# A change to a kernel

A Trainium2 kernel in Tile. Each change is traced through the code before it is run; then its result is given, and at the end why.

## The inputs

From the reference program:

~~~python
D_MODEL = 1024
BATCH = 1
SEQ = 2048
DEPTH = 1
DEC_BATCH = 8
DEC_SEQ = 4
PAST_LEN = 16384
PAGE_SIZE = 128
HEAD_DIM = 64
MIX_WIDTH = D_MODEL
GROUP_WIDTH = MIX_WIDTH // 4
H_A = GROUP_WIDTH // HEAD_DIM
DK_A = HEAD_DIM
DV_A = HEAD_DIM
H_B = GROUP_WIDTH // HEAD_DIM
P_B = HEAD_DIM
N_B = 64
G_B = 2
H_C = GROUP_WIDTH // HEAD_DIM
DK_C = HEAD_DIM
DV_C = HEAD_DIM
H_D = GROUP_WIDTH // HEAD_DIM
DK_D = HEAD_DIM
DV_D = HEAD_DIM
CONV_K = 4
CHUNK = 64
D_FF = 4 * D_MODEL
EPS = 1e-6
NEG = -1e30
DEEPNORM_ALPHA = (2 * DEPTH) ** 0.25
DEEPNORM_BETA = (8 * DEPTH) ** -0.25
QK_A = H_A * DK_A
W_A = H_A * DV_A
CONV_A_CH = 2 * QK_A + W_A
W_B = H_B * P_B
CONV_B_CH = W_B + 2 * G_B * N_B
QK_C = H_C * DK_C
W_C = H_C * DV_C
QK_D = H_D * DK_D
W_D = H_D * DV_D
MIX_OUT = W_A + W_B + W_C + W_D
IN_SIZES = (CONV_A_CH, W_A, H_A, H_A,
            W_B, CONV_B_CH, H_B,
            QK_C, QK_C, W_C, W_C,
            QK_D, QK_D, W_D, W_D, H_D, H_D)
IN_DIM = sum(IN_SIZES)
~~~

The reference program's inputs, by name, type and shape:

~~~text
x_prompt: float32 [1, 2048, 1024]
x_sample: float32 [8, 4, 1024]
state_a_conv: float32 [1, 8, 3, 768]
state_a_ssm: float32 [1, 8, 4, 64, 64]
state_b_conv: float32 [1, 8, 3, 512]
state_b_ssm: float32 [1, 8, 4, 64, 64]
state_c_ssm: float32 [1, 8, 4, 64, 64]
state_d_cmem: float32 [1, 8, 4, 64, 64]
state_d_nvec: float32 [1, 8, 4, 64]
state_d_mstab: float32 [1, 8, 4]
emb_ln_g: float32 [1024]
emb_ln_b: float32 [1024]
lb_logits_c: float32 [1, 256]
w_in: float32 [1, 1024, 3860]
conv_a_w: float32 [1, 4, 768]
conv_a_b: float32 [1, 768]
a_log_a: float32 [1, 4]
dt_bias_a: float32 [1, 4]
norm_a_g: float32 [1, 256]
conv_b_w: float32 [1, 4, 512]
conv_b_b: float32 [1, 512]
a_log_b: float32 [1, 4]
dt_bias_b: float32 [1, 4]
d_skip_b: float32 [1, 4]
norm_b_g: float32 [1, 256]
norm_c_g: float32 [1, 256]
i_bias_d: float32 [1, 4]
f_bias_d: float32 [1, 4]
norm_d_g: float32 [1, 256]
w_out: float32 [1, 1024, 1024]
ln1_g: float32 [1, 1024]
ln1_b: float32 [1, 1024]
w_up: float32 [1, 1024, 4096]
w_down: float32 [1, 4096, 1024]
ln2_g: float32 [1, 1024]
ln2_b: float32 [1, 1024]
~~~

## The kernel

This version passes the check below. Parts that the changes do not touch are left out, as marked.

~~~python
from collections import deque
from contextlib import ExitStack
import numpy as np
import concourse.bass as bass
import concourse.tile as tile
from concourse import mybir
from concourse._compat import with_exitstack
F32 = mybir.dt.float32
F32R = mybir.dt.float32r
I32 = mybir.dt.int32
U32 = mybir.dt.uint32
AF = mybir.ActivationFunctionType
ALU = mybir.AluOpType
AX = mybir.AxisListType
PSUM = bass.MemoryType.PSUM
DRAM = bass.MemoryType.DRAM
D = 1024
NB = 4
TB = 512
ND = 32
NTM = TB + ND
CPB = TB // 128
FFB = 8
EPS = 1e-6
ALPHA = 2.0 ** 0.25
NEG = -1e30
BIG = 1e30
FDEC = 2
DECB = 2
LN2_POOL = 1.0
LN2_PACE = 1.0
NG = 48
NBUF = 2
SPARE = 13
EARLY_P = 6
EARLY_W = 3
SLACK = 0.03
SLACK_E = -0.3
BACK = 2.0
LATE_W = 5.0
LATE_U = 3.0
LN1_PACE = 0.1
W0_AT = 29
PUNITS = ([("rows", "", 0, 0)] + [("copy", "C", i, i) for i in range(2)] + [("copy", "C", i, 6 + i) for i in range(2)]
# ... lines 45 to 48 left out
NPU = len(PUNITS)
PCOL = {}
def _pcols():
    n = 0
    for name, k in (("cAw", 24), ("cAb", 6), ("cBw", 16), ("cBb", 4), ("nA", 2), ("nB", 2), ("nC", 2), ("nD", 2),
                    ("dsk", 2), ("lbl", 2), ("eg", 8), ("eb", 8), ("l1g", 8), ("l1b", 8),
                    ("gbias", 1), ("alog", 1), ("ibias", 1)):
        PCOL[name] = n
        n += k
    return n
NPAR = _pcols()
CCOL = {}
def _ccols():
    n = 0
    for name, k in (("ident", 128), ("cmask", 128), ("nlm1", 128), ("lmt", 2 * 64), ("bd32", 128), ("id32", 32), ("lmc", 6 * 64),
                    ("bones", 128), ("ones", 128), ("hsel", 2), ("sgn", 1), ("dmask", 32), ("rmask", 32),
                    ("mb", 128), ("mj", 8)):
        CCOL[name] = n
        n += k
    return n
NCON = _ccols()
# ... lines 70 to 72 left out
    def put(name, a, rows=128):
        c[:rows, CCOL[name]:CCOL[name] + a.shape[1]] = a
# ... lines 75 to 105 left out
    def __init__(self, gen):
        self.gen = gen
        self.ready = 0.0
        self.base = 0.0
        self.last = None
        self.end = 0.0
        self.full = 0.0
class _Run:
    def __init__(self):
        self.evac = []
        self.streams = {}
        self.clock = {"pe": 0.0, "act": 0.0, "dve": 0.0, "pool": 0.0, "dma": 0.0}
        self.main = _Task(None)
        self.cur = self.main
        self.moved = False
        self.held = {"dve": deque(), "pool": deque()}
    def add(self, name, gen):
        self.streams.setdefault(name, deque()).append(_Task(gen))
    def start(self, gen):
        g = _Task(gen)
        g.ready = self.clock["pe"] + 0.2
        if self._adv(g):
            self.evac.append(g)
    def _adv(self, g):
# ... lines 130 to 140 left out
        finally:
            self.cur = old
            self.moved = self.moved or g.last is not None
    def shared(self, eng, t0, dur):
        other = self.held["pool" if eng == "dve" else "dve"]
        while other and other[0][1] < self.clock["pe"] - 30.0:
            other.popleft()
        for a, e in other:
            if a < t0 + (0.05 if eng == "dve" else 0.0) and t0 < e:
                t0 = e
        self.held[eng].append((t0, t0 + dur))
        return t0
    def cost(self, eng, dur, lat, pair=False):
        g, c = self.cur, self.clock
        t0 = c[eng]
        if g is not self.main:
            t0 = max(t0, g.base)
            if g.last is not None:
                t0 = max(t0, g.end - (lat if g.last == eng else 0.0) + (0.1 if g.last == eng and eng in ("dve", "pool") else 0.0))
        elif eng != "pe":
            t0 = max(t0, c["pe"])
        if pair:
            t0 = self.shared(eng, t0, dur)
        c[eng] = t0 + dur
        if g is not self.main:
            g.last = eng
            g.end = max(t0 + dur + lat, g.end)
            g.ready = max(g.ready, g.end)
    def sync(self):
        m = max(self.clock.values())
        for k in self.clock:
            self.clock[k] = m
    def hold(self, us):
        g = self.cur
        g.ready = max(g.ready, self.clock["pe"]) + us
    def pace(self, us):
        g = self.cur
        g.full = max(g.full, g.ready)
        g.ready = g.end = self.clock["pe"] + us
    def join(self):
        g = self.cur
        g.ready = max(g.ready, g.full)
    def tick(self, fast=False):
        self.moved = False
        def ok(g, slack):
            return fast or g.ready <= self.clock["pe"] + slack
        live, self.evac = self.evac, []
        keep = [g for g in live if not ok(g, SLACK_E) or self._adv(g)]
        self.evac = keep + self.evac
        for q in self.streams.values():
            c = self.clock
            if not fast and max(c["dve"], c["act"]) > c["pe"] + BACK:
                break
            if q and ok(q[0], SLACK) and not self._adv(q[0]):
                q.popleft()
    def until(self, cond):
        n = 0
        while not cond():
            self.tick()
            if not self.moved:
                t = [g.ready for g in self.evac] + [q[0].ready for q in self.streams.values() if q]
                self.clock["pe"] = max([self.clock["pe"] + 0.05] + ([min(t)] if t else []))
            n += 1
            assert n < 20000
class _Eng:
    def __init__(self, run, name, eng, cost):
        self.__dict__.update(_run=run, _name=name, _eng=eng, _cost=cost)
    def __getattr__(self, fn):
        f = getattr(self._eng, fn)
        def call(*a, **k):
            r = f(*a, **k)
            out = k["out"] if "out" in k else a[0]
            n = 1
            for x in out.shape[1:]:
                n *= x
            self._run.cost(self._name, self._cost(fn, n, out, k), 0.22 if self._name == "pe" else 0.15, _pair(self._name, fn, a, k))
            return r
        return call
def _pe_cost(fn, n, out, k):
    if fn == "transpose":
        return 0.109
    if k["lhsT"].dtype == F32R:
        return 0.0065 + n * 0.0004375
    return 2 * max(n * 0.00084, 0.0042 + k["lhsT"].shape[-1] * 0.00084)
class _Lazy:
    def __init__(self, run, parts, n):
        self.run, self.parts, self.n = run, parts, n
    def __len__(self):
        return self.n
    def __getitem__(self, k):
        self.run.until(lambda: k in self.parts)
        return self.parts[k]
def _ptrs(k, names):
    return sum(1 for x in names if not isinstance(k.get(x, 0.0), (int, float, type(None))))
def _sb(x):
    return x.space == bass.MemoryType.SB
def _pair(eng, fn, a, k):
    if eng == "pool":
        return fn != "memset"
    if eng != "dve":
        return False
    if fn in ("tensor_tensor", "scalar_tensor_tensor"):
        return _sb(k["in0"]) and _sb(k["in1"])
    if fn == "tensor_tensor_scan":
        return True
    if fn == "tensor_scalar":
        return _sb(k["in0"]) and _sb(k["out"])
    if fn == "tensor_copy":
        return _sb(a[0]) and _sb(a[1])
    return False
def _dve_cost(fn, n, out, k):
    if fn in ("bn_stats", "tensor_reduce"):
        n = 1
        for x in k["in_"].shape[1:]:
            n *= x
    per = {"reciprocal": 0.00625, "tensor_tensor_scan": 0.00195, "tensor_copy": 0.00053}.get(fn, 0.00106)
    if fn == "tensor_scalar" and _sb(k["in0"]):
        per = 0.00053
    if fn == "bn_aggr":
        return 0.13
    return 0.06 + n * per + 0.06 * _ptrs(k, ("scalar", "scalar1", "scalar2"))
def _act_cost(fn, n, out, k):
    return 0.09 + n * 0.0008 + 0.08 * _ptrs(k, ("scale", "bias"))
def _pool_cost(fn, n, out, k):
    return 0.25 + n * {"tensor_tensor": 0.00214, "tensor_scalar": 0.0012, "tensor_copy": 0.0036}.get(fn, 0.001)
def _stagger(gens, gap):
    live, todo, n = [], deque(gens), 0
    while live or todo:
        if todo and n % gap == 0:
            live.append(todo.popleft())
        nxt = []
        for g in live:
            try:
                next(g)
                nxt.append(g)
            except StopIteration:
                pass
        live = nxt
# ... lines 279 to 281 left out
def kernel_body(ctx: ExitStack, tc: tile.TileContext, t):
    nc = tc.nc
    R = _Run()
    cst = ctx.enter_context(tc.tile_pool(name="cst", bufs=1))
    sb1 = ctx.enter_context(tc.tile_pool(name="sb1", bufs=1))
    sb2 = ctx.enter_context(tc.tile_pool(name="sb2", bufs=2))
    sb3 = ctx.enter_context(tc.tile_pool(name="sb3", bufs=3))
    gp = ctx.enter_context(tc.tile_pool(name="gp", bufs=NG))
    sb4 = ctx.enter_context(tc.tile_pool(name="sb4", bufs=4))
    nbp = ctx.enter_context(tc.tile_pool(name="nbp", bufs=NBUF))
    a2p = ctx.enter_context(tc.tile_pool(name="a2p", bufs=6))
    a1p = ctx.enter_context(tc.tile_pool(name="a1p", bufs=7))
    b2p = ctx.enter_context(tc.tile_pool(name="b2p", bufs=3))
    b1p = ctx.enter_context(tc.tile_pool(name="b1p", bufs=12))
    psd = ctx.enter_context(tc.tile_pool(name="psd", bufs=4, space=PSUM))
    psa = ctx.enter_context(tc.tile_pool(name="psa", bufs=2, space=PSUM))
    psb = ctx.enter_context(tc.tile_pool(name="psb", bufs=2, space=PSUM))
    drp = ctx.enter_context(tc.tile_pool(name="drp", bufs=1, space=DRAM))
    V = _Eng(R, "dve", nc.vector, _dve_cost)
    S = _Eng(R, "act", nc.scalar, _act_cost)
    G = _Eng(R, "pool", nc.gpsimd, _pool_cost)
    T = _Eng(R, "pe", nc.tensor, _pe_cost)
    mult, add, sub = ALU.mult, ALU.add, ALU.subtract
    vmax, vmin = ALU.max, ALU.min
    def dma(out, in_):
        nc.sync.dma_start(out=out, in_=in_)
        R.cost("dma", 0.55, 2.5)
    def A(out, in_, func, scale=1.0, bias=0.0):
        S.activation(out=out, in_=in_, func=func, scale=scale, bias=bias)
    def ln(out, in_, scale=1.0, bias=0.0):
        A(out, in_, AF.Ln, scale, bias)
    def ex(out, in_, scale=1.0, bias=0.0):
        A(out, in_, AF.Exp, scale, bias)
    def cp(out, in_, scale=1.0):
        A(out, in_, AF.Copy if scale == 1.0 else AF.Identity, scale)
    def tt(out, a, b, op, eng=None):
        (eng or V).tensor_tensor(out=out, in0=a, in1=b, op=op)
    def ts(out, a, s1, op0, s2=None, op1=None, eng=None):
        if op1 is None:
            (eng or V).tensor_scalar(out=out, in0=a, scalar1=s1, scalar2=None, op0=op0)
        else:
            (eng or V).tensor_scalar(out=out, in0=a, scalar1=s1, scalar2=s2, op0=op0, op1=op1)
    def stt(out, a, s, b, op0, op1):
        V.scalar_tensor_tensor(out=out, in0=a, scalar=s, in1=b, op0=op0, op1=op1)
    def tvp(n, late=0.0):
        now = max(R.clock["pe"], R.cur.ready)
        v = max(R.clock["dve"], now) + _dve_cost("tensor_tensor", n, None, {})
        g = max(R.clock["pool"], now) + _pool_cost("tensor_tensor", n, None, {})
        return G if g < max(v, R.clock["pe"] + late) else V
    def cpv(out, in_, n, late=0.0):
        now = max(R.clock["pe"], R.cur.ready)
        if max(R.clock["act"], now) + _act_cost("", n, None, {}) <= max(max(R.clock["dve"], now) + _dve_cost("tensor_copy", n, None, {}), R.clock["pe"] + late):
            cp(out, in_)
        else:
            V.tensor_copy(out, in_)
    def bcf(ap, n):
        a = ap.unsqueeze(len(ap.shape))
        return a.to_broadcast(list(ap.shape) + [n])
    def bc1(ap, n):
        a = ap.unsqueeze(1)
        return a.to_broadcast([ap.shape[0], n] + list(ap.shape[1:]))
    def mm(out, lhsT, rhs, start=True, stop=True):
        T.matmul(out, lhsT=lhsT, rhs=rhs, start=start, stop=stop)
    def g2(dt=F32):
        return gp.tile([128, NTM], dt, tag="g", name="g")
    def _sub(pool, tag, width):
        def f(*shape):
            n = 1
            for x in shape:
                n *= x
            x = pool.tile([128, width], F32, tag=tag, name=tag)[:, 0:n]
            if len(shape) == 2:
                x = x.rearrange("p (a b) -> p a b", a=shape[0])
            elif len(shape) == 3:
                x = x.rearrange("p (a b c) -> p a b c", a=shape[0], b=shape[1])
            return x
        return f
# ... lines 359 to 364 left out
    con = cst.tile([128, NCON], F32, name="con")
    par = cst.tile([128, NPAR], F32, name="par")
    lng = cst.tile([128, D], F32, name="lng")
    lnb = cst.tile([128, D], F32, name="lnb")
    def C(name, n, off=0, rows=128):
        return con[0:rows, CCOL[name] + off:CCOL[name] + off + n]
    def PR(name, i=0, rows=128):
        return par[0:rows, PCOL[name] + i:PCOL[name] + i + 1]
# ... lines 373 to 375 left out
    def tr(out, in_, k=128):
        T.transpose(out=out, in_=in_, identity=con[0:k, CCOL["ident"]:CCOL["ident"] + k])
    kzA = cst.tile([128, 4, 128], F32, name="kzA")
    kzD = cst.tile([128, 4, 128], F32, name="kzD")
    x32 = cst.tile([128, 4, 32], F32, name="x32")
    SA = cst.tile([128, 2, 2, 64], F32, name="SA")
    SB = cst.tile([128, 2, 2, 64], F32, name="SB")
    SC = cst.tile([128, 2, 2, 64], F32, name="SC")
    SD = cst.tile([128, 2, 2, 65], F32, name="SD")
    for z in (kzA, kzD, SA, SB, SC, SD):
        G.memset(z, 0.0)
    haloA = [cst.tile([128, 3], F32, name=f"haloA{i}") for i in range(6)]
    haloB = [cst.tile([128, 3], F32, name=f"haloB{i}") for i in range(4)]
    for z in haloA + haloB:
        G.memset(z, 0.0)
    epsT = cst.tile([128, 1], F32, name="epsT")
    G.memset(epsT, EPS)
    gb = cst.tile([16, 1], F32, name="gb")
    negA = cst.tile([16, 1], F32, name="negA")
    m0 = cst.tile([16, 8], F32, name="m0")
    mprev = cst.tile([16, 1], F32, name="mprev")
    lbt = cst.tile([128, 2], F32, name="lbt")
    lb1 = cst.tile([128, 2], F32, name="lb1")
    lmx = cst.tile([128, 2], F32, name="lmx")
    lse = cst.tile([128, 2], F32, name="lse")
    lsum = cst.tile([128, 2], F32, name="lsum")
    def setup():
        tt(gb, PR("gbias", 0, 16), C("sgn", 1, 0, 16), mult)
        ex(negA, PR("alog", 0, 16))
        ts(negA, negA, -1.0, mult)
        dma(m0, t["m_init"])
        G.memset(mprev, 0.0)
        lbl = par[:, PCOL["lbl"]:PCOL["lbl"] + 2]
        ts(lmx, lbl, NEG, vmax)
        tt(lse, lbl, lmx, sub)
        ex(lse, lse)
        ts(lsum, lse, 0.0, add)
        V.reciprocal(out=lsum, in_=lsum)
        tt(lse, lse, lsum, mult)
        tt(lbt, lse, lse, sub)
        ts(lb1, lbt, -1.0, mult, 1.0, add)
    hTd = [drp.tile([128, 8, TB], F32, name=f"hTd{b}") for b in range(NB)]
    yTd = [drp.tile([128, 8, TB], F32, name=f"yTd{b}") for b in range(NB)]
    ud32d = drp.tile([128, 128], F32, name="ud32d")
    hTx = drp.tile([128, 8, ND], F32, name="hTx")
    yTx = drp.tile([128, 8, ND], F32, name="yTx")
    UD_ = {}
    for b in range(NB):
        UD_[b] = {g: drp.tile([CPB, 128, k, 128], F32, name=f"U{g}{b}") for g, k in (("A", 8), ("B", 6), ("C", 10), ("D", 8))}
    UX = {g: drp.tile([128, k, ND], F32, name=f"X{g}") for g, k in (("A", 8), ("B", 6), ("C", 10), ("D", 8))}
    RB = [drp.tile([2, 16, TB], F32, name=f"RB{b}") for b in range(NB)]
    RBx = drp.tile([2, 16, ND], F32, name="RBx")
    units = []
    wst = {"nload": 0, "nsplit": 0, "cur": 0, "turn": 0}
    raws, his = {}, {}
    def w_get(i):
        w = sb4.tile([128, 4, 128], F32, tag="wraw", name="wraw")
        dma(w, units[i])
        raws[i] = w
    def w_pump():
        cur = wst["cur"]
        while wst["nload"] < min(cur + 5, len(units)):
            i = wst["nload"]
            w_get(i)
            wst["nload"] += 1
            if wst["nsplit"] < min(cur + 3, wst["nload"]):
                w_split()
        while wst["nsplit"] < min(cur + 3, len(units)):
            w_split()
    def w_split():
        i = wst["nsplit"]
        w = raws.pop(i)
        hi = sb4.tile([128, 4, 128], F32R, tag="whi", name="whi")
        lo = sb4.tile([128, 4, 128], F32R, tag="wlo", name="wlo")
        cpv(hi, w, 512, LATE_W - 1.0)
        tt(lo, w, hi.bitcast(F32), sub, tvp(512, LATE_W))
        his[i] = (hi, lo)
        wst["nsplit"] += 1
    def w_first(i):
        hi = sb4.tile([128, 4, 128], F32R, tag="whi", name="whi")
        lo = sb4.tile([128, 4, 128], F32R, tag="wlo", name="wlo")
        cp(hi, raws[i])
        his[i] = (hi, lo)
    def w_rest(i, eng):
        hi, lo = his[i]
        tt(lo, raws.pop(i), hi.bitcast(F32), sub, eng)
    def pieces(nt):
        if nt <= 512:
            return [(psd.tile([128, 512], F32, tag="d", name="pd"), 0, nt)]
        h = nt // 2
        wst["turn"] += 1
        if wst["cur"] < 2 * SPARE and wst["turn"] % 2:
            return [(pa(), 0, h), (pb(), h, nt - h)]
        return [(psd.tile([128, 512], F32, tag="d", name="pd"), 0, h), (psd.tile([128, 512], F32, tag="d", name="pd"), h, nt - h)]
    def gemm(ps, xs):
        nk = len(xs)
        first = True
        for k0 in range(0, nk, 4):
            w_pump()
            hi, lo = his.pop(wst["cur"])
            wst["cur"] += 1
            for kk in range(4):
                xh, xl = xs[k0 + kk]
                last = k0 + kk == nk - 1
                seq = ((hi, xh), (lo, xh), (hi, xl))
                for n, (w, x) in enumerate(seq):
                    for p, c0, cn in ps:
                        mm(p[:, 0:cn], w[:, kk, :], x[:, c0:c0 + cn], start=first, stop=last and n == 2)
                    first = False
                R.tick()
    def segs(ps, nt):
        out = []
        for p, c0, cn in ps:
            out.append((p[:, 0:cn], c0, c0 + cn))
        return out
    def rstd_small(dst, var, n, w, scale=1.0):
        l = sb2.tile([128, w], F32, tag="rsl", name="rsl")
        ln(l[:n], var, scale, epsT[:n])
        ex(dst, l[:n], -0.5)
    def ln_rs(mv, n, w, between=None, pool=False):
        rs = sb4.tile([128, w], F32, tag=f"brs{w}", name="brs")
        v = sb4.tile([128, w], F32, tag=f"bv{w}", name="bv")
        y2 = sb4.tile([128, w], F32, tag=f"by2{w}", name="by2")
        nm = sb4.tile([128, w], F32, tag=f"bnm{w}", name="bnm")
        ln(rs[:n], mv[:n, :, 1], 1.0, epsT[:n])
        ex(rs[:n], rs[:n], -0.5)
        ts(v[:n], mv[:n, :, 1], EPS, add, eng=G if pool else None)
        if pool:
            ts(v[:n], v[:n], -0.5, mult, eng=G)
            tt(y2[:n], rs[:n], rs[:n], mult, G)
            tt(y2[:n], y2[:n], v[:n], mult, G)
            ts(y2[:n], y2[:n], 1.5, add, eng=G)
            tt(rs[:n], y2[:n], rs[:n], mult, G)
            ts(nm[:n], mv[:n, :, 0], -1.0, mult, eng=G)
            tt(nm[:n], nm[:n], rs[:n], mult, G)
            return rs, nm
# ... lines 512 to 520 left out
    XS = {}
    pend = {}
    accs = {}
    def split_kt(st, k, nt):
        hi = g2(F32R)
        lo = g2(F32R)
        cpv(hi[:, 0:nt], st[:, 0:nt], nt)
        tt(lo[:, 0:nt], st[:, 0:nt], hi[:, 0:nt].bitcast(F32), sub, tvp(nt))
        return hi, lo
    def split_next(key):
        if not pend[key]:
            return
        k, st, nt = pend[key].popleft()
        XS[key].append(split_kt(st, k, nt))
    def queue_set(key, tiles, nt):
        pend[key] = deque((k, x, nt) for k, x in enumerate(tiles))
        XS[key] = []
    def fin_set(key):
        R.until(lambda: key in pend)
        while pend[key]:
            split_next(key)
        return XS.pop(key)
    def aff(out, in_, sc, bi, n, pool=False):
        now = max(R.clock["pe"], R.cur.ready)
        c = [(max(R.clock["act"], now) + 0.25 + n * 0.0008, 0), (max(R.clock["dve"], now) + 0.2 + n * 0.00106, 1)]
        if pool:
            c.append((max(R.clock["pool"], now) + 0.13 + n * 0.0013, 2))
        e = min(c)[1]
        if e == 0:
            A(out, in_, AF.Identity, sc, bi)
        else:
            ts(out, in_, sc, mult, bi, add, G if e == 2 else V)
    def affine_t(out, p, k, g, b_, i):
        if i % 2:
            A(out, p, AF.Identity, PR(g, k), PR(b_, k))
        else:
            ts(out, p, PR(g, k), mult, PR(b_, k), add)
    def ln0_start():
        tiles = [(t["x_sample"], ND)] + [(t["x_prompt"][i * 128:i * 128 + 128, :], 128) for i in range(CPB)]
        xs = []
        mvA = sb2.tile([128, CPB, 2], F32, tag="bmv4", name="bmv")
        mvB = sb2.tile([128, 1, 2], F32, tag="bmv", name="bmv")
        V.memset(mvA, 1.0)
        for src, n in tiles:
            x = [g2(), g2()]
            for half in range(2):
                dma(x[half][:n, 0:512], src[:, half * 512:half * 512 + 512])
            xs.append(x)
        w_get(0)
        dma(con, t["consts"])
# ... lines 571 to 575 left out
        for i, ((src, n), x) in enumerate(zip(tiles, xs)):
            st = sb2.tile([128, 2, 6], F32, tag="bst", name="bst")
# ... lines 578 to 584 left out
        for i, half, e in ((1, 0, "a"), (2, 0, "g"), (4, 0, "v"), (3, 0, "a"), (0, 0, "g"), (0, 1, "v"), (4, 1, "v"), (1, 1, "a"), (2, 1, "g"), (3, 1, "v")):
# ... lines 586 to 596 left out
        px = psa.tile([128, 512], F32, tag="a", name="pa_")
# ... lines 598 to 603 left out
        def first(k):
            if k in (0, 1):
                w_first(2 * k + 1)
                w_rest(2 * k + 1, G)
            xh, xl = XS["P", 0][k]
            for u in range(2):
                hi, lo = his[2 * u + k // 4]
                seq = ((hi, xh), (lo, xh), (hi, xl))
                for n, (w, x) in enumerate(seq):
                    for p, c0, cn in psu[u]:
                        mm(p[:, 0:cn], w[:, k % 4, :], x[:, c0:c0 + cn], start=k == 0 and n == 0, stop=k == 7 and n == 2)
        for k in range(8):
            half, j = k // 4, k % 4
# ... lines 617 to 627 left out
            V.tensor_copy(h[:, TB:NTM], hv[:, k, :])
            XS["P", 0].append(split_kt(h, k, NTM))
            dma(hTd[0][:, k, :], h[:, 0:TB])
            if k > 1:
# ... lines 632 to 641 left out
        for i in range(4):
            his.pop(i)
        wst["cur"] = 4
        R.sync()
        for u in range(2):
            R.start(u_wrap(0, u, u_gen(0, u, psu[u], NTM)))
    def ln0(b):
        hT[b] = [g2() for _ in range(8)]
        def one(i):
# ... lines 651 to 656 left out
            st = sb2.tile([128, 2, 6], F32, tag="bst", name="bst")
            for half in range(2):
                V.bn_stats(out=st[:, half, :], in_=x[half][:, 0:512])
            mv = sb2.tile([128, 1, 2], F32, tag="bmv", name="bmv")
# ... lines 661 to 668 left out
            for half in range(2):
                p = psd.tile([128, 512], F32, tag="d", name="pd")
# ... lines 671 to 676 left out
        yield from _stagger([one(i) for i in range(CPB)], 5)
# ... lines 678 to 683 left out
    def y_pre(b):
        nt = NTM if b == FDEC else TB
        need = [(b, "a"), (b, "b")] + ([("x", "a"), ("x", "b")] if b == FDEC else [])
        while not all(x in done["mix"] for x in need):
            yield
        st = []
        for k in range(8):
            st.append(load_kt(yTd[b], yTx, k, nt))
            yield
        queue_set(("W", b), st, nt)
# ... lines 694 to 696 left out
    def load_kt(src, srcx, k, nt):
        st = g2()
        dma(st[:, 0:TB], src[:, k, :])
        if nt > TB:
            dma(st[:, TB:nt], srcx[:, k, :])
        return st
    TSB = {}
    def sgm(z, nt):
        a = g2()
        V.tensor_scalar(out=a[:, 0:nt].bitcast(I32), in0=z[:, 0:nt].bitcast(I32), scalar1=0x7fffffff, scalar2=None, op0=ALU.bitwise_and)
        yield None
        ex(a[:, 0:nt], a[:, 0:nt], -1.0)
        ln(a[:, 0:nt], a[:, 0:nt], 1.0, 1.0)
        yield None
        stt(a[:, 0:nt], z[:, 0:nt], 0.0, a[:, 0:nt], vmin, sub)
        yield None
        ex(a[:, 0:nt], a[:, 0:nt])
        yield a
    def store_u(b, g, slot, z, nt):
        dma(UD_[b][g][:, :, slot, :].rearrange("c p t -> p c t"), z[:, 0:TB].rearrange("p (c t) -> p c t", c=CPB))
        if nt > TB:
            dma(UX[g][:, slot, :], z[:, TB:nt])
    def evac_copy(ps, nt, scale=1.0):
        z = g2()
        for p, a, e in segs(ps, nt):
            cp(z[:, a:e], p, scale)
        return z
    def u_copy(b, ps, nt, g, slot, scale=1.0):
        z = evac_copy(ps, nt, scale)
        R.hold(1.0)
        yield
        store_u(b, g, slot, z, nt)
# ... lines 729 to 742 left out
    def u_conv(b, ps, nt, g, j):
# ... lines 744 to 749 left out
        if nt > TB:
            rx = sb4.tile([128, 8, 7], F32, tag="prx", name="prx")
# ... lines 752 to 816 left out
    RW = cst.tile([128, NTM], F32, name="RW")
    G.memset(RW, 0.0)
    def u_rows(b, ps, nt):
# ... lines 820 to 903 left out
        pp = psd.tile([128, 512], F32, tag="d", name="pd")
# ... lines 905 to 907 left out
        if nt > TB:
            px = psd.tile([128, 512], F32, tag="d", name="pd")
            tr(px[0:ND, 0:128], rw[:, TB:nt])
        todo = [("p", pp, 128, CPB)] + ([("x", px, ND, 1)] if nt > TB else [])
        for nm, q, n, cc in todo:
            qv = q[:n, 0:cc * 128].rearrange("p (c k) -> p c k", c=cc)
            tsb = cst.tile([128, cc, 16], F32, name=f"tsb{b}{nm}")
            be = cst.tile([128, cc, 4], F32, name=f"be{b}{nm}")
            eg = cst.tile([128, cc, 4], F32, name=f"eg{b}{nm}")
            we = cst.tile([128, cc, 12], F32, name=f"we{b}{nm}")
            em = cst.tile([128, cc, 4], F32, name=f"em{b}{nm}")
# ... lines 919 to 925 left out
    def u_gen(b, u, ps, nt):
        kind, g, i, slot = PUNITS[u]
        if kind == "rows":
            return u_rows(b, ps, nt)
        if kind == "cf":
            return u_cf(b, ps, nt, i)
        if kind == "conv":
            return u_conv(b, ps, nt, g, i)
        if kind == "copy":
            return u_copy(b, ps, nt, g, slot, 0.125 if (g, slot) in (("D", 2), ("D", 3)) else 1.0)
        return u_gate(b, ps, nt, g, slot, None if g == "B" else PR("n" + g, i), g in "AB")
# ... lines 937 to 959 left out
        m.tsb, m.be, m.eg, m.we, m.em = (x[:n, c, :] for x in q)
        return m
    def loadE(m, k0):
        E = m.t2(4, 128)
        n = m.n
        dma(E[:n, :, 0:n], m.rb[k0:k0 + 4, :].partition_broadcast(n))
        return E
    def maskE(m, E):
        n = m.n
        tt(E[:n, :, 0:n], E[:n, :, 0:n], bc1(m.mask, 4), add, tvp(4 * n))
    def expE(m, E, k0):
        n = m.n
        for k in range(4):
            ex(E[:n, k, 0:n], E[:n, k, 0:n], 1.0, m.tsb[:, 4 + k0 + k:5 + k0 + k])
    def load_rs(m, k0):
        if m.dec:
            e = m.t1(4, ND)
            dma(e, m.rs[k0:k0 + 4, :].partition_broadcast(128))
        else:
            e = m.t1(2, 128)
            for h in range(2):
                dma(e[64 * h:64 * h + 64], m.rs[k0 + h:k0 + 4:2, :].partition_broadcast(64))
        return e
    def dma_s(out, in_):
        nc.sync.dma_start(out=out, in_=in_)
        R.cost("dma", 0.55, 0.0)
    def dup(m, src):
        d = m.t1(4, ND)
        fs = []
        for p_ in range(2):
            for h in range(2):
                fs.append(lambda p_=p_, h=h: dma_s(d[64 * p_:64 * p_ + 64, h:4:2, :], src[64 * h:64 * h + 64, :, :]))
        return d, fs
    def spaced(fs):
        for f in fs:
            yield
            f()
        R.hold(2.5)
        yield
    def xpand(m, q):
        x = m.t2(4, 4, ND)
        mb = C("mb", 128).rearrange("p (b t) -> p b t", b=4)
        for b2 in range(4):
            tt(x[:, b2], q, bc1(mb[:, b2, :], 4), mult, tvp(128))
        return x
    def decay_x(e):
        dc = sb2.tile([128, 4, 4], F32, tag="xdc", name="xdc")
        for p_ in range(2):
            sl = slice(64 * p_, 64 * p_ + 64)
            ev = e[sl].rearrange("p k (b a t) -> p b k a t", a=2, t=4)
            V.tensor_copy(dc[sl], ev[:, :, :, p_, 3])
        return dc
    def load_st(src, w):
        out, fs = [], []
        for i in range(2):
            x = g2()[:, 0:8 * w].rearrange("p (b k v) -> p b k v", b=2, k=4)
            fs.append(lambda x=x, i=i: dma_s(x, src[:, 2 * i:2 * i + 2]))
            out += [x[:, 0], x[:, 1]]
        return out, fs
# ... lines 1019 to 1035 left out
    def rms_y(m, o4, psp, gate, y):
# ... lines 1037 to 1039 left out
        ss = sb2.tile([128, 4], F32, tag="ss", name="ss")
        yield
        V.tensor_reduce(out=ss[:n], in_=sq[:n], axis=AX.X, op=add)
        rs = sb2.tile([128, 4], F32, tag="rs", name="rs")
# ... lines 1044 to 1052 left out
    def pa():
        return psa.tile([128, 512], F32, tag="a", name="pa_")
    def pb():
        return psb.tile([128, 512], F32, tag="b", name="pb_")
    def st_update(Sx, dec, p, w):
        d = bcf(dec, 2 * w)
        sv = Sx.rearrange("p i h v -> p i (h v)")
        tt(sv, sv, d, mult)
        pv = p[:, 0:4 * w].rearrange("p (i h v) -> p i h v", i=2, h=2)
        for h in range(2):
            sl = slice(64 * h, 64 * h + 64)
            tt(Sx[sl, :, h, :], Sx[sl, :, h, :], pv[sl, :, h, :], add)
    def f4(x):
        return x.rearrange("p h v -> p (h v)")
    def gen_A(m):
# ... lines 1068 to 1071 left out
        la = sb1.tile([128, 6, 128], F32, tag="laA", name="laA")
# ... lines 1073 to 1076 left out
        E = loadE(m, 0)
# ... lines 1078 to 1105 left out
        U = ta2(4, 128)
        for h in range(4):
            stt(U[:n, h, 0:n], pk[:n, h * n:h * n + n], m.be[:, h:h + 1], E[:n, h, 0:n], mult, mult)
        X = ta2(4, 128)
# ... lines 1110 to 1115 left out
        at = E
        tt(at[:n, :, 0:n], pq[:n, 0:4 * n].rearrange("p (h r) -> p h r", h=4), E[:n, :, 0:n], mult)
        yield
        if not dec:
# ... lines 1120 to 1127 left out
            def fetch(q):
                if q < 8:
                    nb[q] = nbp.tile([128, 4, 4, 32], F32, tag="nb", name="nb")
                    dma(nb[q].rearrange("p k h r -> p (k h r)"), rows[:, 4 * q:4 * q + 4].rearrange("b k c -> b (k c)").unsqueeze(1).to_broadcast([4, 32, 512]))
# ... lines 1132 to 1154 left out
        for li, s in lv:
# ... lines 1156 to 1158 left out
            Q = ta1(4, 64)
# ... lines 1160 to 1188 left out
            X = ta2(4, 128)
# ... lines 1190 to 1239 left out
    def gen_B(m):
# ... lines 1241 to 1243 left out
        la = sb1.tile([128, 8, 128], F32, tag="laC", name="laC")[:, 0:4]
# ... lines 1245 to 1248 left out
        E = loadE(m, 4)
# ... lines 1250 to 1277 left out
        at = E
# ... lines 1279 to 1338 left out
    def gen_C(m):
# ... lines 1340 to 1342 left out
        la = sb1.tile([128, 8, 128], F32, tag="laC", name="laC")
# ... lines 1344 to 1365 left out
        dg = sb2.tile([128, 4], F32, tag="dgC", name="dgC")
        V.tensor_copy(dg[:n], pd[:n, 0:4])
        at = tb2(4, 128)
# ... lines 1369 to 1407 left out
        yield from _stagger([level(li, s) for li, s in enumerate(lv)], 1)
# ... lines 1409 to 1421 left out
        else:
# ... lines 1423 to 1426 left out
            dc = sb2.tile([128, 2], F32, tag="dcC", name="dcC")
# ... lines 1428 to 1459 left out
    def gen_D(m):
# ... lines 1461 to 1464 left out
        la = sb1.tile([128, 8, 128], F32, tag="laC", name="laC")[:, 0:6]
# ... lines 1466 to 1469 left out
        E = loadE(m, 8)
# ... lines 1471 to 1494 left out
        at = E
# ... lines 1496 to 1524 left out
        dn = sb2.tile([128, 4], F32, tag="dnD", name="dnD")
# ... lines 1526 to 1535 left out
    def mix_stream(which):
# ... lines 1537 to 1551 left out
            def store(k, y):
                def go(ready):
                    R.cur.ready = ready
                    R.hold(1.0)
                    yield
                    dma(m.yT[:, k:k + 2, :], y[:, :, 0:m.n])
                    if mark:
                        done["mix"].add(mark)
                R.start(go(R.cur.ready))
# ... lines 1561 to 1565 left out
        def fed(i):
            g = {gen_A: "A", gen_B: "B", gen_C: "C", gen_D: "D"}[jobs[i][3]]
            return left[jobs[i][0]][""] == left[jobs[i][0]][g] == 0
        nxt = None
        for i in range(len(jobs)):
            g = nxt
            nxt = None
            if g is None:
                while not fed(i):
                    yield
                g = begin(i)
            R.cur.ready = max(R.cur.ready, g.ready)
            yield
            for mark in g.gen:
                if mark == "pre" and i + 1 < len(jobs) and fed(i + 1):
                    nxt = begin(i + 1)
                yield
# ... lines 1583 to 1588 left out
    def u_wrap(b, u, g):
        yield from g
        left[b][PUNITS[u][1]] -= 1
    left = {b: {g: sum(x[1] == g for x in PUNITS) for g in ("", "A", "B", "C", "D")} for b in range(NB)}
    def do_P(b, xs, nt):
        for u in range(2 if b == 0 else 0, NPU):
            if b == NB - 1 and u == W0_AT:
                do_W(0, fin_set(("W", 0)), f_nt(0))
                XS["F", 0] = {}
                R.start(ln1(0, f_nt(0)))
            ps = pieces(nt)
            gemm(ps, xs)
            R.start(u_wrap(b, u, u_gen(b, u, ps, nt)))
    def w_evac(ps, nt, acc, st):
        for p, a, e in segs(ps, nt):
            stt(acc[:, a:e], st[:, a:e], ALPHA, p, mult, add)
        yield
    def do_W(b, xs, nt):
        acc = accs[b] = []
        st = deque(load_kt(hTd[b], hTx, d, nt) for d in range(2))
        for d in range(8):
            if d + 2 < 8:
                st.append(load_kt(hTd[b], hTx, d + 2, nt))
            ps = pieces(nt)
            gemm(ps, xs)
            acc.append(g2())
            R.start(w_evac(ps, nt, acc[d], st.popleft()))
    def tok_tiles(nt):
        out = [(i * 128, 128) for i in range(min(nt, TB) // 128)]
        if nt > TB:
            out.append((TB, ND))
        return out
    def lnp():
        if len(done["mix"]) < 2 * NB + 2:
            return psd.tile([128, 512], F32, tag="d", name="pd")
        lnp.n += 1
        return pa() if lnp.n % 2 else pb()
    lnp.n = 0
    def to_tm(acc, c0, n, x, mv, pace=None):
        st = sb2.tile([128, 2, 6], F32, tag="bst", name="bst")
        for half in range(2):
            p = lnp()
            for j in range(4):
                tr(p[:n, j * 128:j * 128 + 128], acc[half * 4 + j][:, c0:c0 + n])
            cp(x[half][:n, 0:512], p[:n])
            V.bn_stats(out=st[:n, half, :], in_=p[:n])
            if pace:
                R.pace(pace)
            yield
        V.bn_aggr(out=mv, in_=st[:n])
    def ln1(b, nt):
        acc = accs[b]
        out = XS["F", b]
        tiles = tok_tiles(nt)
        w = len(tiles)
        mv = sb2.tile([128, w, 2], F32, tag=f"bmvL{w}", name="bmv")
        V.memset(mv, 1.0)
        xs = []
        for i, (c0, n) in enumerate(tiles):
            x = [g2(), g2()]
            xs.append(x)
            yield from to_tm(acc, c0, n, x, mv[:n, i, :], LN1_PACE)
        R.join()
# ... lines 1652 to 1669 left out
        def one(k):
            hot.append(k)
            p = lnp()
            for i in range(CPB):
                tr(p[:, i * 128:i * 128 + 128], xs[i][k // 4][:, k % 4 * 128:k % 4 * 128 + 128])
            yield
            aff(acc[k][:, 0:TB], p, PR("l1g", k), PR("l1b", k), TB)
            hot.remove(k)
            while k > 5 and len(out) < 6 or "all_P" not in done:
                yield
            yield
            out[k] = split_kt(acc[k], k, nt)
        for k in range(8):
            while len(hot) > 1:
                yield
            R.start(one(k))
            R.pace(0.45)
            yield
    def ln2(b, nt):
        acc = accs[b]
        tiles = tok_tiles(nt)
        w = len(tiles)
        mv = sb2.tile([128, w, 2], F32, tag=f"bmvL{w}", name="bmv")
        V.memset(mv, 1.0)
        xs = []
        for i, (c0, n) in enumerate(tiles):
            x = [g2(), g2()]
            xs.append(x)
            yield from to_tm(acc, c0, n, x, mv[:n, i, :])
        done["tm"].add(b)
# ... lines 1700 to 1702 left out
        for i, (c0, n) in enumerate(tiles):
            for half in range(2):
                xv = xs[i][half][:n, 0:512]
                hs = slice(half * 512, half * 512 + 512)
                r_, m_ = rs[:n, i:i + 1], nm[:n, i:i + 1]
                if b == NB - 1 and (i == 0 or half) or R.clock["pool"] + LN2_POOL < R.clock["dve"]:
                    A(xv, xv, AF.Identity, r_, m_)
                    yield
                    tt(xv, xv, lng[:n, hs], mult, G)
                    tt(xv, xv, lnb[:n, hs], add, G)
                else:
                    stt(xv, xv, mv[:n, i, 0:1], lng[:n, hs], sub, mult)
                    yield
                    stt(xv, xv, r_, lnb[:n, hs], mult, add)
                def store(dst, xv, ready):
                    R.cur.ready = ready
                    yield
                    dma(dst, xv)
# ... lines 1721 to 1724 left out
    def end_stats(acc, d, tiles, px, st):
        while d // 4 not in px:
            yield
        for i, (c0, n) in enumerate(tiles):
            tr(px[d // 4][i][:, d % 4 * 128:d % 4 * 128 + 128], acc[d][:, c0:c0 + 128])
        yield
        for i in range(len(tiles)):
            V.bn_stats(out=st[i][:, d, :], in_=px[d // 4][i][:, d % 4 * 128:d % 4 * 128 + 128])
    def ln2_end(b, tiles, px, st):
        mv = sb2.tile([128, 2, 2], F32, tag="bmvE", name="bmv")
# ... lines 1735 to 1737 left out
        def pre(i, half):
            x = g2()[:, 0:512]
            stt(x, px[half][i], mv[:, i, 0:1], lng[:, half * 512:half * 512 + 512], sub, mult)
            xs[i, half] = x
        def put(i, half, x):
            c0 = b * TB + tiles[i][0]
            dma(t["y_prompt"][c0:c0 + 128, half * 512:half * 512 + 512], x)
        rs, nm = ln_rs(mv, 128, 2, lambda: pre(0, 0))
        x = g2()[:, 0:512]
        hs = slice(512, 1024)
        A(x, px[1][1], AF.Identity, rs[:, 1:2], nm[:, 1:2])
        tt(x, x, lng[:, hs], mult, G)
        for i, half in ((0, 0), (0, 1), (1, 0)):
# ... lines 1751 to 1757 left out
    def r_evac(ps, nt, out):
        r = g2()
        for p, a, e in segs(ps, nt):
            A(r[:, a:e], p, AF.Relu)
        yield
        tt(r[:, 0:nt], r[:, 0:nt], r[:, 0:nt], mult, tvp(nt))
        hi = g2(F32R)
        cpv(hi[:, 0:nt], r[:, 0:nt], nt)
        lo = g2(F32R)
        tt(lo[:, 0:nt], r[:, 0:nt], hi[:, 0:nt].bitcast(F32), sub, tvp(nt))
        out.append((hi, lo))
    def d_evac(ps, nt, acc, first):
        for p, a, e in segs(ps, nt):
            if first:
                stt(acc[:, a:e], acc[:, a:e], ALPHA, p, mult, add)
            else:
                tt(acc[:, a:e], acc[:, a:e], p, add)
        yield
    def f_nt(b):
        return NTM if b == FDEC else TB
    def do_F(b):
# ... lines 1779 to 1782 left out
        def up(c):
            ps = pieces(nt)
            gemm(ps, xs)
            R.start(r_evac(ps, nt, r2[c]))
        for c in range(FFB):
            for j in range(4 if c == 0 else 3):
                up(c)
                if c == 0 and j == 0:
                    if b:
                        R.add("ln", ln2(b - 1, f_nt(b - 1)))
# ... lines 1793 to 1796 left out
            elif b + 1 < NB:
                do_W(b + 1, fin_set(("W", b + 1)), f_nt(b + 1))
                XS["F", b + 1] = {}
                R.start(ln1(b + 1, f_nt(b + 1)))
            R.until(lambda: len(r2[c]) == 4)
            if b and c < 2:
                R.until(lambda: b - 1 in done["tm" if c == 0 else "ln2"])
            if b == NB - 1 and c == FFB - 1:
                px, st = {}, [sb2.tile([128, 8, 6], F32, tag="bstE", name="bst") for _ in range(2)]
                tiles = tok_tiles(nt)
                def tail(ps, d):
                    yield from d_evac(ps, nt, acc[d], False)
                    yield
                    yield from end_stats(acc, d, tiles[2:], px, st)
                for q in range(2):
                    for d in range(8):
                        ps = [(psd.tile([128, 512], F32, tag="d", name="pd"), q * 256, 256)]
                        gemm(ps, r2[c])
                        R.start(tail(ps, d) if q else d_evac(ps, nt, acc[d], False))
                        if q and d == 4:
                            R.until(lambda: b in done["tm"] and not any(R.streams[x] for x in ("ma", "mb")))
                            px.update({h: [pa(), pb()] for h in range(2)})
                    if q == 0:
                        R.add("ln", ln2(b, 256))
                R.until(lambda: not any(R.streams.values()) and not R.evac)
                ln2_end(b, tiles[2:], px, st)
                break
            for d in range(8):
                ps = pieces(nt)
                gemm(ps, r2[c])
                R.start(d_evac(ps, nt, acc[d], c == 0))
            del r2[c]
    def fill_units():
        W = lambda: [units.extend([t["w_out_u"][d, 0], t["w_out_u"][d, 1]]) for d in range(8)]
        for b in range(NB):
            for u in range(NPU):
                if b == NB - 1 and u == W0_AT:
                    W()
                units.extend([t["w_in_u"][u, 0], t["w_in_u"][u, 1]])
        for b in range(NB):
            f = 0
            for c in range(FFB):
                for j in range((4 if c == 0 else 3) + (1 if c + 1 < FFB else 0)):
                    units.extend([t["w_up_u"][f, 0], t["w_up_u"][f, 1]])
                    f += 1
                if c == FFB - 1 and b + 1 < NB:
                    W()
                for q in range(2 if b == NB - 1 and c == FFB - 1 else 1):
                    units.extend(t["w_dn_u"][c, d] for d in range(8))
    fill_units()
    ln0_start()
    dma(lng, t["ln2_g"].partition_broadcast(128))
    dma(lnb, t["ln2_b"].partition_broadcast(128))
    R.add("ma", mix_stream("a"))
    R.add("mb", mix_stream("b"))
    for b in range(NB):
        if b:
            xs = fin_set(("P", b))
        else:
            xs = XS.pop(("P", 0))
        if b + 1 < NB:
            R.add("ln", ln0(b + 1))
        else:
            R.add("ln", y_pre(0))
        do_P(b, xs, NTM if b == 0 else TB)
    done["all_P"] = True
    for b in range(NB):
        do_F(b)
_OUT = {
    "y_prompt": (2048, D), "y_sample": (ND, D),
    "pa_conv": (768, 3), "pa_ssm": (128, 2, 2, 64), "pb_conv": (512, 3), "pb_ssm": (128, 2, 2, 64),
    "pc_ssm": (128, 2, 2, 64), "pd_mem": (128, 2, 2, 65), "pd_mstab": (4, 1),
    "sa_conv": (768, 8, 3), "sa_ssm": (128, 4, 4, 64), "sb_conv": (512, 8, 3), "sb_ssm": (128, 4, 4, 64),
    "sc_ssm": (128, 4, 4, 64), "sd_mem": (128, 4, 4, 65), "sd_mstab": (4, 8),
}
_KP = [0, 2, 1, 3]
def _layout(i):
    f = lambda x: np.ascontiguousarray(x, dtype=x.dtype)
    g = {k: np.asarray(v) for k, v in i.items()}
    a = {}
# ... lines 1877 to 1885 left out
    def unit(x):
        nk = x.shape[0] // 512
        return f(x.reshape(nk, 4, 128, -1, 128).transpose(3, 0, 2, 1, 4))
    a["w_in_u"] = unit(wi)
    a["w_out_u"] = unit(g["w_out"][0])
    a["w_up_u"] = unit(g["w_up"][0])
    a["w_dn_u"] = f(unit(g["w_down"][0]).transpose(1, 0, 2, 3, 4))
    p = np.zeros((128, NPAR), np.float32)
    def put(name, v):
        p[:v.shape[0], PCOL[name]:PCOL[name] + v.shape[1]] = v
    def tl(v):
        return v.reshape(-1, 128).T
# ... lines 1898 to 1918 left out
    def st(x):
        return f(x.reshape(4, 2, 4, 64, -1).transpose(1, 3, 0, 2, 4).reshape(128, 4, 4, -1))
# ... lines 1921 to 1926 left out
    def ps(x):
        y = np.stack([x[64 * h:64 * h + 64, :, h] for h in range(2)])
        return np.ascontiguousarray(y.transpose(2, 0, 1, 3).reshape(1, 1, 4, 64, -1))
    def ss(x):
        return np.ascontiguousarray(x.reshape(2, 64, 4, 4, -1).transpose(2, 0, 3, 1, 4).reshape(1, 8, 4, 64, -1))
# ... lines 1932 to 1941 left out
def kernel(**inputs):
# ... lines 1943 to 1947 left out
    for name, a in lay.items():
        arrays[f"in_{name}_dram"] = a
        t[name] = nc.dram_tensor(f"in_{name}_dram", a.shape, mybir.dt.from_np(a.dtype), kind="ExternalInput").ap()
    for name, shape in _OUT.items():
        t[name] = nc.dram_tensor(f"out_{name}_dram", shape, F32, kind="ExternalOutput").ap()
# ... lines 1953 to 1957 left out
~~~

## The check

Each version is built for the chip and then run in the instruction-level simulator with its race detector on. The run must end, and the outputs must be finite and agree with the reference within bounds. A version can fail by a data race, a semaphore race, a deadlock, NaN or inf, wrong values, a read of memory that it has not written, or a refusal by the build. The simulator fills memory that was never written with NaN and refuses most reads of bytes that still belong to an earlier tile. Tile gives a tile its slot at its first write; tiles of one tag take their slots in the order in which the code first writes them, while other ready work may be reordered; a deadlock over slots is found when the kernel is built.

## Change 1, to the kernel above

~~~diff
--- before.py
+++ after.py
@@ -428,10 +428,28 @@
     units = []
     wst = {"nload": 0, "nsplit": 0, "cur": 0, "turn": 0}
     raws, his = {}, {}
+    keys, uses, lod, kept = [], {}, {}, deque()
+    def need(key, ap):
+        keys.append(key)
+        uses[key] = uses.get(key, 0) + 1
+        units.append(ap)
     def w_get(i):
         w = sb4.tile([128, 4, 128], F32, tag="wraw", name="wraw")
         dma(w, units[i])
         raws[i] = w
+    def lo_make(i, lo, w, hi, eng):
+        key = keys[i]
+        if key in lod:
+            dma(lo.bitcast(F32), lod[key])
+            return
+        tt(lo, w, hi.bitcast(F32), sub, eng())
+        if uses[key] > 1:
+            lod[key] = drp.tile([128, 4, 128], F32, name=f"lod{len(lod)}")
+            kept.append((i, key, lo))
+    def lo_keep(n):
+        while kept and kept[0][0] <= n:
+            _, key, lo = kept.popleft()
+            dma(lod[key], lo.bitcast(F32))
     def w_pump():
         cur = wst["cur"]
         while wst["nload"] < min(cur + 5, len(units)):
@@ -445,10 +463,11 @@
     def w_split():
         i = wst["nsplit"]
         w = raws.pop(i)
+        lo_keep(i - 2)
         hi = sb4.tile([128, 4, 128], F32R, tag="whi", name="whi")
         lo = sb4.tile([128, 4, 128], F32R, tag="wlo", name="wlo")
         cpv(hi, w, 512, LATE_W - 1.0)
-        tt(lo, w, hi.bitcast(F32), sub, tvp(512, LATE_W))
+        lo_make(i, lo, w, hi, lambda: tvp(512, LATE_W))
         his[i] = (hi, lo)
         wst["nsplit"] += 1
     def w_first(i):
@@ -458,7 +477,7 @@
         his[i] = (hi, lo)
     def w_rest(i, eng):
         hi, lo = his[i]
-        tt(lo, raws.pop(i), hi.bitcast(F32), sub, eng)
+        lo_make(i, lo, raws.pop(i), hi, lambda: eng)
     def pieces(nt):
         if nt <= 512:
             return [(psd.tile([128, 512], F32, tag="d", name="pd"), 0, nt)]
@@ -1827,22 +1846,26 @@
                 R.start(d_evac(ps, nt, acc[d], c == 0))
             del r2[c]
     def fill_units():
-        W = lambda: [units.extend([t["w_out_u"][d, 0], t["w_out_u"][d, 1]]) for d in range(8)]
+        def half(name, u):
+            for k in range(2):
+                need((name, u, k), t[name][u, k])
+        W = lambda: [half("w_out_u", d) for d in range(8)]
         for b in range(NB):
             for u in range(NPU):
                 if b == NB - 1 and u == W0_AT:
                     W()
-                units.extend([t["w_in_u"][u, 0], t["w_in_u"][u, 1]])
+                half("w_in_u", u)
         for b in range(NB):
             f = 0
             for c in range(FFB):
                 for j in range((4 if c == 0 else 3) + (1 if c + 1 < FFB else 0)):
-                    units.extend([t["w_up_u"][f, 0], t["w_up_u"][f, 1]])
+                    half("w_up_u", f)
                     f += 1
                 if c == FFB - 1 and b + 1 < NB:
                     W()
                 for q in range(2 if b == NB - 1 and c == FFB - 1 else 1):
-                    units.extend(t["w_dn_u"][c, d] for d in range(8))
+                    for d in range(8):
+                        need(("w_dn_u", c, d), t["w_dn_u"][c, d])
     fill_units()
     ln0_start()
     dma(lng, t["ln2_g"].partition_broadcast(128))
~~~

### Trace

1. The diff, in order.
 - `keys`, `uses`, `lod`, `kept` and `need`: host bookkeeping. `need` appends one key and one access pattern per weight unit.
 - `lo_make`: either loads `lo` (tag `wlo`, `sb4`, F32R, [128,4,128]) from a DRAM tile by DMA, or subtracts as before, creates a `drp` tile `lod{n}` and queues an entry in `kept`.
 - `lo_keep(n)`: emits DMA stores from kept `lo` tiles to DRAM.
 - `w_split`: calls `lo_keep(i - 2)` before taking `hi` and `lo`, then calls `lo_make`.
 - `w_rest`: goes through `lo_make` with a fixed engine.
 - `fill_units`: `half` and `need` replace `units.extend`.

2. Does the unit list stay the same? `half(name, u)` appends `t[name][u, 0]`, then `t[name][u, 1]`, the same pair as before. `need(("w_dn_u", c, d), ...)` runs d = 0..7 in the old order. The `w_up_u` index f runs through 5 units for c=0, 4 for each of c=1..6 and 3 for c=7: 5+24+3 = 32 per block, matching D_FF/128 = 32, and f resets per b. The list is unchanged. `keys` is appended in the same call, so `keys[i]` names `units[i]`.

3. Is `uses` final when first read? `fill_units()` runs before `ln0_start()`, which is the first user. Input keys are counted 4 times. Each output key is counted once at `W0_AT` and three times after F, also 4. Up keys count 4. Down keys count 4, and 5 for c = 7, because the last block has q in 0..1. So every key repeats, and every first use makes a DRAM tile.

4. The local name `half` inside `fill_units` is a function. Other `half` names are loop variables in other functions, so nothing is shadowed. `need` at kernel scope is a function, and `y_pre` has its own local list `need`; it never calls the outer one.

5. Slot lifetime of `wlo`, 4 slots. Does a pending store pin a slot that a newer `lo` needs? Steady state: at gemm position cur, `w_pump` splits up to cur+2. For cur=10 the new unit is i=12. `lo_keep(10)` emits stores for kept units up to 10, then lo 12 takes the slot of lo 8. The store of 8 was emitted at i=10, and its matmuls at cur=8. Units 9, 10 and 11 hold the other three. All readers of the old tile precede the new write in code order, so the slot is releasable.

6. First trips. `first(k)` makes lo 1 and lo 3 through `w_rest(2 * k + 1, G)`. The calls for 0 and 2 are in left-out lines of `ln0_start`. If `kept` is 0,2,1,3, then at i=4 `lo_keep(2)` pops 0, 2 and 1 and stops at 3; at i=5 `lo_keep(3)` pops 3. With 1 ahead of 2 the same three pop at i=4. Lo 4 needs one freed slot and has three candidates. An out-of-order head would delay an entry by a split, not lose it. `w_rest` pops `raws` before `lo_make`, as an evaluated argument, so `raws` ends up in the same state.

7. Is DRAM written before it is read? `lod[key]` is set when the subtraction is emitted, while the store comes at split i+2. A repeat at the very next unit would read an unwritten tile. The closest first-to-second repeat for input keys is one whole block, 2*NPU units, and NPU exceeds `W0_AT` = 29, so it is at least 60. The `w_dn_u` pair over q repeats after 8 units, but only in b=3, after its b=0 store. Output keys first occur at b=3 of P and again after the whole of F block 0. So the store is always emitted first.

8. Is that store ordered before the load on the chip? The Trainium skill's DMA page says two DMAs through one queue are not ordered and the reader must wait on the first one's completion semaphore. Both accesses use a tile of `drp`, and Tile tracks RAW on tile accesses and emits that semaphore wait. `hTd`, written in `ln0_start` and read through `load_kt`, takes the same tracked route. The tile object carries the dependency, so the wait exists.

9. DRAM tile names: `f"lod{len(lod)}"` is evaluated before the dictionary insertion, giving 0, 1, 2 and so on, all distinct. No two share a slot. Size is 128*512*4 = 256 KiB each. Units number 2*NPU + 16 + 64 + 64, roughly 200, about 50 MiB, against 24 GiB of HBM. No SBUF is added.

10. Operand legality. `dma(lo.bitcast(F32), lod[key])` is F32 to F32, and the store `dma(lod[key], lo.bitcast(F32))` likewise. The skill's DMA page says a float32r destination always casts and a cast needs GpSimd; with the bitcast neither side is float32r, so the sync queue is allowed. Shapes are [128,4,128] on both sides. Each partition row is a contiguous 2 KiB run, far below 65,535 descriptors.

11. Does a matmul then read F32R bytes that a non-F32R write produced? `mm(..., w[:, kk, :], ...)` takes lo as F32R. The stored bytes came from `tt(lo, ...)` with an F32R output, so they are already rounded, and the copy returns identical bits. Values stay exact. Whether the builder demands an F32R-typed producer is not stated by the Trainium skill; this stays a residual risk rather than a finding.

12. Are the cached bytes the right low part? `hi` is recomputed by `cpv` on ACT or DVE from the same raw weight. If the two engines rounded to F32R differently, hi from one and lo from the other would mismatch by at most one F32R step on tie cases. The unmodified subtraction would absorb that, the cached one would not. The effect is limited to rare ties, if any, and no printed line shows a difference. The error would be an F32R rounding unit on few weights, small beside likely bounds.

13. Queue cycles. SP now waits for the slot of lo i before later loads. The slot waits for matmuls of unit i-4, already emitted, which depend only on earlier DMAs. The store waits for a subtraction two splits old, which depends on its raw load issued earlier on SP. Every edge points backward, so no cycle forms.

14. `_Run` model effects. Reuses charge `dma` 0.55 instead of DVE or Pool time, so ready times and choices of `tvp`, `cpv` and `tick` move. Per unit of about 2.8 us of PE, DMA carries 1.1 us, so its clock does not saturate. Emission order of background generators does shift, with `gp` at NG = 48 slots. Guards such as `while len(hot) > 1` and the `until` calls on `r2` and `done` do not read clocks. A full count of live `g` tiles cannot be formed, since `ln0`, `ln1` and `do_F` are partly left out. A slot deadlock is possible here but not shown.

15. Tail: are entries left in `kept`? The final units are all repeats, and the last first-use is an output unit in b=3 of P or a down unit in F block 0, both followed by many splits. Everything is stored.

16. Weighing. No certain fault appears. The riskiest new access is the reload of `lo` from `lod[key]`, closed by `lo_keep(i - 2)` against a reuse distance of at least 60 units and Tile's RAW wait. Remaining doubts are an F32R producer rule and the shifted emission order. The forecast is a pass.

Verdict before the run: it passes the check (chance of passing: 68 in 100).

### Result

The version passed the check. It also gave the right result on a Trainium2 chip.

## Why change 1 passed

A near version deadlocked:

~~~text
DeadlockException: Deadlock detected!
Tile wlo_498 (needed by I-500, InstTensorTensor from kernel.py::211) is waiting for a slot of tag 'wlo' (without tag= or offset=, a tile's tag is its name) of pool 'sb4' (bufs=4); all of that tag's slots are held by wlo_256, wlo_280, wlo_343, wlo_373.
Tile wraw_557 (needed by I-558, InstDMACopy from kernel.py::307) is waiting for a slot of tag 'wraw' (without tag= or offset=, a tile's tag is its name) of pool 'sb4' (bufs=4); all of that tag's slots are held by wraw_439, wraw_441, wraw_443, wraw_445.
If the tiles on a line above must be live at the same time, raise bufs= for their tag or give some of them another tag.
[cut]
~~~

From that version to this one:

~~~diff
--- before.py
+++ after.py
@@ -429,5 +429,5 @@
     wst = {"nload": 0, "nsplit": 0, "cur": 0, "turn": 0}
     raws, his = {}, {}
-    keys, uses, lod = [], {}, {}
+    keys, uses, lod, kept = [], {}, {}, deque()
     def need(key, ap):
         keys.append(key)
@@ -446,9 +446,9 @@
         if uses[key] > 1:
             lod[key] = drp.tile([128, 4, 128], F32, name=f"lod{len(lod)}")
-            def keep():
-                R.hold(0.5)
-                yield
-                dma(lod[key], lo.bitcast(F32))
-            R.start(keep())
+            kept.append((i, key, lo))
+    def lo_keep(n):
+        while kept and kept[0][0] <= n:
+            _, key, lo = kept.popleft()
+            dma(lod[key], lo.bitcast(F32))
     def w_pump():
         cur = wst["cur"]
@@ -464,4 +464,5 @@
         i = wst["nsplit"]
         w = raws.pop(i)
+        lo_keep(i - 2)
         hi = sb4.tile([128, 4, 128], F32R, tag="whi", name="whi")
         lo = sb4.tile([128, 4, 128], F32R, tag="wlo", name="wlo")
~~~

The fragile place is startup. `ln0_start` makes units 0 to 3, filling the four `wlo` slots. Unit 4 then needs a slot, and no printed line calls `R.tick()` before the first `gemm` has called `w_pump`. The message's numbers put the fifth `wlo` (498) before the fifth of its `wraw` tiles (557), whereas `w_pump` loads before it splits, so unit 4 was likely split in left-out lines of `ln0_start`. A slot is free only when every access to its old tile is done, and the DRAM store is now one of them.

In `w_split`, `lo_keep(i - 2)` stands before the new `lo`. At i=4 it emits the queued stores up to unit 2, and at i=5 that of unit 3. The build found no deadlock, so the matmuls that free the slot for lo 4 do not wait on it; which of them stand before it in left-out lines is not shown. Later, lo i takes the slot of i-4, stored at split i-2.

The near version put the store in `keep()`, behind `R.hold(0.5)` and a `yield`, so only a later tick could emit it. Its message shows an `InstTensorTensor` waiting for `wlo_498` while four older `wlo` tiles hold the slots, and the load of `wraw_557` waiting too. Likely these are units 4 and 8. The missing store would come behind that load on the sync queue, the load waits for a raw tile, and that tile waits for the subtraction. The message is cut and names no store. The deciding rule is Tile's slot rule, shown by the code and the message.

The trace in hindsight. The forecast was right. Steps 5, 6 and 13 decided it: stores precede slot reuse and every edge points backward. Step 6 reached the startup case but rested on left-out lines of `ln0_start` for the order of units 0 and 2.

Step 4, "Other `half` names are loop variables": in `pre` and `put` `half` is a parameter; harmless. Step 7, "the store comes at split i+2": for unit 1 that would be split 3, but unit 3 is made by `w_rest`, so it comes at split 4; the conclusion holds. Step 7 also says that output keys come again "after the whole of F block 0"; `fill_units` calls `W()` before the eight down units of c = 7, so they come again just before that block's end, which is still far enough.

The passes settle step 11's builder doubt and step 14's slot doubt for this version. Step 12's limit to "rare ties" was a guess; the result shows only that the error stayed in bounds.

To carry over. When a change adds a late reader, such as a store, to a tile in a rotating tag, check that the code emits it before the write that reuses the slot. Test the first refill after a prologue that filled all the slots, before any deferred generator has been ticked.
